# Hybrid S5 state-space and sparse-attention block with squared-ReLU MLP

A Trainium2 kernel in Tile, and a series of changes to it. Each change is traced through the code, then its result is given.

The kernel projects the normalised input with split fp32 matmuls, runs an S5 state-space branch as background steps beside the projections, and then computes three-branch attention per group and query block. The gated branches are projected and added to the residual, kept as transposed rows `X2` and stored in `xD`. The MLP runs as two-by-two block products with seven multiplications each: `H2.run` makes the up rows, `relu2` squares their ReLU and multiplies them by `rs2`, and the `Group` objects feed the down products. TensorE accumulates in PSUM tiles from `S_tile` and `B_tile`, ScalarE and VectorE evacuate them and, with GpSimd, split operands in SBUF, and SP moves data through DRAM tiles such as `sD` and `hD`. Tile orders every read after the write it depends on and gives each tag its slots in the order in which the code writes them.

## The inputs

The reference program's inputs, by name, type and shape:

~~~text
x: float32 [1, 1024, 1024]
norm1_g: float32 [1, 1024]
w_in: float32 [1, 1024, 3864]
ssm_a_re: float32 [1, 32, 64]
ssm_a_im: float32 [1, 32, 64]
ssm_log_dt: float32 [1, 32]
ssm_b_re: float32 [1, 32, 64, 16]
ssm_b_im: float32 [1, 32, 64, 16]
ssm_c_re: float32 [1, 32, 16, 64]
ssm_c_im: float32 [1, 32, 16, 64]
ssm_d: float32 [1, 512]
ssm_w_glu: float32 [1, 512, 512]
ssm_b_glu: float32 [1, 512]
cmp_pe_k: float32 [1, 32, 64]
cmp_pe_v: float32 [1, 32, 64]
cmp_wk1: float32 [1, 2048, 128]
cmp_wk2: float32 [1, 128, 64]
cmp_wv1: float32 [1, 2048, 128]
cmp_wv2: float32 [1, 128, 64]
q_norm_g: float32 [1, 64]
k_norm_g: float32 [1, 3, 64]
w_proj_ssm: float32 [1, 512, 1024]
w_proj_nsa: float32 [1, 512, 1024]
w_out: float32 [1, 1024, 1024]
norm2_g: float32 [1, 1024]
w_up: float32 [1, 1024, 4096]
w_down: float32 [1, 4096, 1024]
~~~

## The kernel

This version passes the check below. Parts that the changes do not touch are left out, as marked.

~~~python
from contextlib import ExitStack
import numpy as np
import concourse.bass as bass
import concourse.tile as tile
from concourse import mybir
from concourse._compat import with_exitstack
F32 = mybir.dt.float32
F32R = mybir.dt.float32r
I32 = mybir.dt.int32
AF = mybir.ActivationFunctionType
ALU = mybir.AluOpType
AX = mybir.AxisListType
PSUM = bass.MemoryType.PSUM
DRAM = bass.MemoryType.DRAM
EPS = 1e-6
NEG = -1e30
MAGIC = 12582912.0
GC = 0.7978845608028654
TWO_PI = 6.283185307179586
CH = 1.2734375
BC = ("u2b", "u3b", "hps", "cps", "ctp", "kp", "ip", "yp", "ktp", "qp", "op", "wT2", "wT3", "wB22", "dnc")
NH = 8
NBC = dict(b=2, c=2)
PERIOD = 6
FILL0, FILL1 = 10.0, 0.41
PB = 9
CY = 4
ATT = dict(op=("o", 1), b=("p", 3), c=("p", 3))
LAG = 2
QSTEP = 4
NP0 = 2
SLOPES = [2.0 ** -(h + 1) for h in range(8)]
@with_exitstack
def hybrid_block(ctx: ExitStack, tc: tile.TileContext, A, out):
    nc = tc.nc
    PE, ACT, DVE, POOL, SP = nc.tensor, nc.scalar, nc.vector, nc.gpsimd, nc.sync
    def pool(name, es=ctx, bufs=1, **kw):
        if kw.get("space") is None:
            kw["reuse_waits"] = "tile"
        return es.enter_context(tc.tile_pool(name=name, bufs=bufs, **kw))
    const = pool("const")
    dram = pool("dram", space=DRAM)
    psS = pool("psS", bufs=2, space=PSUM)
    pses = [ExitStack()]
# ... lines 45 to 51 left out
    def S_tile(name, shape=(128, 1024)):
        return psS.tile(list(shape), F32, tag="S", name=name)
    def B_tile(name, shape=(128, 512)):
        tag = "c" if name in BC else "b"
        tag, n = tags[0].get(name, tags[0].get(tag, (tag, NBC[tag])))
        return psB[0].tile(list(shape), F32, tag=tag, bufs=n, name=name)
    def load(p, name, shape, tag=None):
        t = p.tile(list(shape), F32, name="c_" + name, tag=tag or "c_" + name)
        SP.dma_start(out=t, in_=A[name])
        return t
    def mm3(o, lh, ll, rh, rl, first, last):
        PE.matmul(out=o, lhsT=lh, rhs=rh, start=first, stop=False)
        PE.matmul(out=o, lhsT=lh, rhs=rl, start=False, stop=False)
        PE.matmul(out=o, lhsT=ll, rhs=rh, start=False, stop=last)
    def tt(e, o, a, b, op):
        e.tensor_tensor(out=o, in0=a, in1=b, op=op)
    def mul(e, o, a, b):
        tt(e, o, a, b, ALU.mult)
    def ts(e, o, a, s1, op0, s2=None, op1=None):
        if op1 is None:
            e.tensor_scalar(out=o, in0=a, scalar1=s1, scalar2=None, op0=op0)
        else:
            e.tensor_scalar(out=o, in0=a, scalar1=s1, scalar2=s2, op0=op0, op1=op1)
    def stt(o, a, s, b, op0, op1):
        DVE.scalar_tensor_tensor(out=o, in0=a, scalar=s, in1=b, op0=op0, op1=op1)
    def act(o, i, func=AF.Copy, **kw):
        ACT.activation(out=o, in_=i, func=func, **kw)
    def split(hi, lo, src, lo_eng=None):
        act(hi, src)
        tt(lo_eng or POOL, lo, src, hi.bitcast(F32), ALU.subtract)
    def split_scaled(hi, lo, src, s):
        act(hi, src, scale=s)
        stt(lo, src, s, hi.bitcast(F32), ALU.mult, ALU.subtract)
    def rsqrt(p, dst, a, tag):
        sh = list(a.shape)
        i = p.tile(sh, I32, name=tag + "i")
        t = p.tile(sh, F32, name=tag + "t")
        ts(DVE, i, a.bitcast(I32), 1, ALU.logical_shift_right)
        ts(DVE, i, i, -1.0, ALU.mult, float(0x5F3759DF), ALU.add)
        y = i[:].bitcast(F32)
        for it in range(3):
            mul(DVE, t, y, y)
            stt(t, t, -0.5, a, ALU.mult, ALU.mult)
            stt(dst if it == 2 else y, t, 1.5, y, ALU.add, ALU.mult)
    g1 = load(const, "g1", (128, 8))
    warm = const.tile([128, 1], F32, name="warm")
# ... lines 98 to 103 left out
    rstd = cA.tile([128, 8], F32, name="rstd")
    rbc = cB.tile([128, 1024], F32, name="rbc")
    gates = cA.tile([128, 8, 24], F32, name="gates")
    class Weights:
        def __init__(self, p, size, nr, nh):
            self.p, self.size, self.nr, self.nh = p, size, nr, nh
        def get(self, name, src, lo_eng=None, parts=1):
            n = int(np.prod(src.shape[1:]))
            raw = self.p.tile([128, self.size], F32, tag="wr", bufs=self.nr, name=name + "r")
            h = self.p.tile([128, self.size], F32R, tag="wh", bufs=self.nh, name=name + "h")
            l = self.p.tile([128, self.size], F32R, tag="wl", bufs=self.nh, name=name + "l")
            for i in reversed(range(parts)):
                a = slice(i * n // parts, (i + 1) * n // parts)
                SP.dma_start(out=raw[:, a] if parts > 1 else raw[:, :n], in_=src[:, a] if parts > 1 else src)
                split(h[:, a], l[:, a], raw[:, a], lo_eng)
            if len(src.shape) == 3:
                return tuple(t[:, :n].rearrange("p (a b) -> p a b", a=src.shape[1]) for t in (h, l))
            return h[:, :n], l[:, :n]
    uD = dram.tile([4, 8, 16, 8, 128], F32, name="uD")
    yD = dram.tile([4, 8, 16, 8, 128], F32, name="yD")
    cD = dram.tile([2, 128, 1024], F32, name="cD")
    oD = dram.tile([4, 128, 1024], F32, name="oD")
    xD = dram.tile([8, 128, 1024], F32, name="xD")
    sD = dram.tile([2, 1024], F32, name="sD")
    hD = dram.tile([32, 128, 1024], F32, name="hD")
    pD = dram.tile([8, 128, 1024], F32, name="pD")
    gD = dram.tile([16, 128, 1024], F32, name="gD")
    rU = cA.tile([128, 128], F32, name="rU")
    wes = ExitStack()
    W = Weights(pool("w", wes), 536, 2, NH)
    qkvD = dram.tile([2, 8, 128, 512], F32, name="qkvD")
    p1 = ExitStack()
    hp = pool("hT", p1)
    hTh = [hp.tile([128, 1024], F32R, name=f"hTh{k}") for k in range(8)]
    hTl = [hp.tile([128, 1024], F32R, name=f"hTl{k}") for k in range(8)]
    xp = pool("xs", p1, bufs=2)
    ms6 = [cA.tile([128, 8, 6], F32, name=f"ms6{g}") for g in range(2)]
    kch, kcl = (cA.tile([128, 2, 64], F32R, name=n) for n in ("kch", "kcl"))
    Vc = cA.tile([128, 2, 2, 64], F32R, name="Vc")
    def xtile(name):
        return xp.tile([128, 1024], F32, tag="xs", name=name)
    s5es = ExitStack()
    cp = pool("cmp", s5es)
    sp = pool("s5p", s5es)
    s5 = pool("s5", s5es, bufs=2)
    ups = [S_tile("u0"), S_tile("u1")]
    ups += [(B_tile(f"u{m}a"), B_tile(f"u{m}b")) for m in (2, 3)]
    def ubank(m, half):
        return ups[m][:, half * 512:(half + 1) * 512] if m < 2 else ups[m][half][:, :]
    HALVES = [slice(0, 512), slice(512, 1024)]
    ss = cA.tile([128, 8], F32, name="ss")
    ss2 = cA.tile([128, 2, 8], F32, name="ss2")
    for k in range(8):
        xs = xtile("xs")
        if k:
            wh, wl = W.get("wu", A["wu"][k], DVE)
        for sl in HALVES if k == 0 else [slice(0, 1024)]:
            tc.keep_in_program_order(SP.dma_start(out=xs[:, sl], in_=A["xT"][k * 128:(k + 1) * 128, sl]))
            split_scaled(hTh[k][:, sl], hTl[k][:, sl], xs[:, sl], g1[:, k:k + 1])
            if k + sl.start == 0:
                wh, wl = W.get("wu", A["wu"][k], DVE, NP0)
        for half, m in ([(h, m) for h in range(2) for m in (2, 3, 0, 1)] if k == 0 else [(h, m) for m in (2, 3, 0, 1) for h in range(2)]):
                ms = slice(m * 128, (m + 1) * 128)
                mm3(ubank(m, half), wh[:, ms], wl[:, ms],
                    hTh[k][:, HALVES[half]], hTl[k][:, HALVES[half]], k == 0, k == 7)
    ident = load(cA, "ident", (128, 128))
    smask = load(cA, "smask", (128, 8))
    ar = load(sp, "a_re", (128, 32))
    ai = load(sp, "a_im", (128, 32))
    ldt = load(sp, "log_dt", (128, 32))
    B1 = load(sp, "b1", (128, 32, 16))
    B2 = load(sp, "b2", (128, 32, 16))
    C1 = load(sp, "c1", (128, 32, 16))
    C2 = load(sp, "c2", (128, 32, 16))
    sgn = load(sp, "sgn", (128, 2))
    eD = load(sp, "dsk", (16, 32, 16))
    kidx = load(sp, "kidx", (128, 128))
    hpi = sp.tile([128, 1], F32, name="hpi")
    DVE.memset(hpi, TWO_PI / 4)
    mul(POOL, eD, eD, ident[0:16, None, 0:16].to_broadcast([16, 32, 16]))
    ts(POOL, C1, C1, sgn[:, 0:1], ALU.mult, 1.0, ALU.mult)
    ts(POOL, C2, C2, -1.0, ALU.mult, 1.0, ALU.mult)
    ts(POOL, B2, B2, sgn[:, 1:2], ALU.mult, 1.0, ALU.mult)
    def sm(name):
        return sp.tile([128, 32], F32, name=name)
    def poly(p, r):
        ts(DVE, p, r, 1.0 / 5040, ALU.mult)
        for c in (1.0 / 720, 1.0 / 120, 1.0 / 24, 1.0 / 6, 0.5, 1.0):
            stt(p, p, c, r, ALU.add, ALU.mult)
    e_n, e_r, e_p = sm("e_n"), sm("e_r"), sm("e_p")
    e_i = sp.tile([128, 32], I32, name="e_i")
# ... lines 195 to 239 left out
    Pr = sp.tile([128, 9, 32], F32, name="Pr")
    Pi = sp.tile([128, 9, 32], F32, name="Pi")
    Gr = sp.tile([128, 8, 32], F32, name="Gr")
    Gi = sp.tile([128, 8, 32], F32, name="Gi")
    cx1 = s5.tile([128, 8, 32], F32, tag="p1", bufs=1, name="cx1")
    cx2 = s5.tile([128, 8, 32], F32, tag="p2", bufs=1, name="cx2")
    def cmul(orr, oi, a_r, a_i, b_r, b_i, n):
        x1, x2 = cx1[:, :n, :], cx2[:, :n, :]
        mul(POOL, x1, a_r, b_r)
        mul(POOL, x2, a_i, b_i)
        tt(POOL, orr, x1, x2, ALU.subtract)
        mul(POOL, x1, a_r, b_i)
        mul(POOL, x2, a_i, b_r)
        tt(POOL, oi, x1, x2, ALU.add)
# ... lines 254 to 260 left out
    for a, n in ((1, 1), (2, 2), (4, 4)):
        bb = lambda P: P[:, a:a + 1, :].to_broadcast([128, n, 32])
        cmul(Pr[:, a + 1:a + 1 + n, :], Pi[:, a + 1:a + 1 + n, :], Pr[:, 1:1 + n, :], Pi[:, 1:1 + n, :], bb(Pr), bb(Pi), n)
    fr, fi, den = sm("fr"), sm("fi"), sm("den")
    mul(DVE, den, ar, ar)
    mul(DVE, e_p, ai, ai)
    tt(DVE, den, den, e_p, ALU.add)
    DVE.reciprocal(out=den, in_=den)
    ai_ = Pi[:, 1, :]
    mul(DVE, fr, nr, ar)
# ... lines 271 to 280 left out
    Fr, Fi = sp.tile([128, 8, 32], F32, name="Fr"), sp.tile([128, 8, 32], F32, name="Fi")
    cmul(Fr, Fi, Gr, Gi, fr[:, None, :].to_broadcast([128, 8, 32]), fi[:, None, :].to_broadcast([128, 8, 32]), 8)
    Gr, Gi = Fr, Fi
    def wblock(name):
        return [W.get(name, A[name][j]) for j in range(4)]
    wa = wblock("wc")
    for t in range(8):
        for hf, sl in enumerate(HALVES):
            xt = s5.tile([128, 512], F32, tag=("T", "zz")[hf], name="xt")
            SP.dma_start(out=xt, in_=A["x"][t * 128:(t + 1) * 128, sl])
            act(xt, xt, AF.Square, accum_out=ss2[:, hf, t:t + 1])
    tt(DVE, ss, ss2[:, 0], ss2[:, 1], ALU.add)
    ts(DVE, ss, ss, 1.0 / 1024, ALU.mult, EPS, ALU.add)
    rsqrt(cA, rstd, ss[:], "r1")
    for m in (2, 3, 0, 1):
        uT = xp.tile([128, 8, 128], F32, tag="xs", name="uT")
        for half in range(2):
# ... lines 298 to 302 left out
                DVE.tensor_copy(out=dst, in_=src)
        SP.dma_start(out=uD[m].rearrange("s c g k -> (c g) s k"), in_=uT)
    gl = cA.tile([128, 8, 24], F32, name="gl")
    def spread():
        for hf, sl in enumerate(HALVES):
            ps = B_tile("pj")
            for t in range(4):
                PE.matmul(out=ps[:, t * 128:(t + 1) * 128], lhsT=rstd[:, 4 * hf + t:4 * hf + t + 1].to_broadcast([128, 128]), rhs=ident,
                          start=True, stop=True)
            act(rbc[:, sl], ps)
        rs = xp.tile([128, 128, 8], F32, tag="xs", name="rs")
        mul(DVE, rs, rbc[:].rearrange("p (k s) -> p k s", s=8), smask[:, None, :].to_broadcast([128, 128, 8]))
        DVE.tensor_reduce(out=rU, in_=rs, axis=AX.X, op=ALU.add)
    def proj_tok(ws, g, c0):
        n = 268 if g == 0 else 256
        na, j0 = (4, 0) if c0 == 0 else (2, 4)
        for t in range(8):
            ps = B_tile("pj")
            o = ps[:, :n]
            sl = slice(t * 128, (t + 1) * 128)
            for k in range(8):
                h, l = ws[k // 2]
                PE.matmul(out=o, lhsT=hTh[k][:, sl], rhs=h[:, k % 2, :], start=k == 0, stop=False)
                PE.matmul(out=o, lhsT=hTl[k][:, sl], rhs=h[:, k % 2, :], start=False, stop=False)
                PE.matmul(out=o, lhsT=hTh[k][:, sl], rhs=l[:, k % 2, :], start=False, stop=k == 7)
            rw = xp.tile([128, 256], F32, tag="rw", bufs=4, name="rw")
            act(rw, ps[:, 0:256], scale=rstd[:, t:t + 1])
            SP.dma_start(out=qkvD[g, t, :, c0:c0 + 256], in_=rw)
            if g == 0:
                j = 0 if c0 == 0 else 12
                ts(DVE, gl[:, t, j:j + 12], ps[:, 256:268], rstd[:, t:t + 1], ALU.mult)
            sq = xp.tile([128, 4, 64], F32, tag="sq", bufs=2, name="sq")
            act(sq[:, 0:na, :], rw[:, 0:na * 64].rearrange("p (a d) -> p a d", a=na), AF.Square)
            DVE.tensor_reduce(out=ms6[g][:, t, j0:j0 + na], in_=sq[:, 0:na, :], axis=AX.X, op=ALU.add)
            yield 1
    def proj_gate(ws):
        for m in range(16):
            w, ws = ws, gate_weights(m + 1) if m < 15 else None
            if m == 14:
                wlast.append(wblock("wq1"))
            for half, sl in enumerate(HALVES):
                ps = B_tile("gt")
                for k in range(8):
                    h, l = w[k // 4]
                    mm3(ps, h[:, k % 4, :], l[:, k % 4, :], hTh[k][:, sl], hTl[k][:, sl], k == 0, k == 7)
                gt = xp.tile([128, 512], F32, tag="gt", bufs=2, name="gt")
                mul(DVE, gt, ps, rbc[:, sl])
                SP.dma_start(out=gD[m][:, sl], in_=gt)
                yield 1
    def gate_weights(m):
        return [W.get("wm", A["wm"][m][:, 4 * i:4 * i + 4, :]) for i in range(2)]
    def proj_cmp(ws):
        for j in range(2):
            ps = S_tile("ck")
            js = slice(j * 128, (j + 1) * 128)
            for half in range(2):
                for k in range(8):
                    h, l = ws[k // 2]
                    mm3(ps[:, HALVES[half]], h[:, k % 2, js], l[:, k % 2, js],
                        hTh[k][:, HALVES[half]], hTl[k][:, HALVES[half]], k == 0, k == 7)
                yield 2 * j
            if j == 0:
                spread()
                yield 4
            cT = xtile("cT")
            mul(DVE, cT, ps, rbc)
            SP.dma_start(out=cD[j], in_=cT)
            stored.append(j)
            if j == 0:
                active.insert(0, cmp_all())
    def cmp_stage(j, nm):
        w1 = [xtile("w1")[:].rearrange("p (a b) -> p a b", a=8) for _ in range(2)]
        for hf in range(2):
            SP.dma_start(out=w1[hf], in_=A["w1" + nm][:, 8 * hf:8 * hf + 8, :])
        w2 = load(cp, "w2" + nm, (128, 64), tag="w2")
        pe = load(cp, "pe" + nm, (128, 16), tag="pe")
        ct = cp.tile([128, 2, 1024], F32, tag="ct", name="ct")
        src = cD[j].rearrange("(g d) t -> d g t", g=2)
# ... lines 381 to 384 left out
        cv = ct[:].rearrange("p g (n i a) -> p g n i a", i=8, a=2)[:, :, :, :, 0]
        hps = B_tile("hps", (128, 2, 64))
        for i in range(16):
            if i % 8 == 0:
# ... lines 389 to 393 left out
        y = cp.tile([128, 2, 63], F32, name="cy")
        w = cp.tile([128, 2, 63], F32, name="cw")
        hid = cp.tile([128, 2, 64], F32, name="hid")
# ... lines 397 to 416 left out
        kc = cp.tile([64, 2, 64], F32, name="kc")
        kd = cp.tile([64, 2, 2, 64], F32, name="ckd")
        kq = kd[:, :, 0, :]
        kr = cp.tile([64, 2], F32, name="kr")
# ... lines 421 to 433 left out
    NB = 4
    def s5_batch(gb):
        gs = slice(gb * NB, gb * NB + NB)
        CW = NB * 128
        def st(tag, name, n=CW, bufs=2):
            return s5.tile([128, n], F32, tag=tag, name=name, bufs=bufs)
        def v3(t):
            return t[:].rearrange("p (g x) -> p g x", g=NB)
        def v4(t):
            return t[:].rearrange("p (g x c) -> p g x c", g=NB, c=16)
        def pw(P, a, n):
            return P[:, a:a + n, gs].rearrange("p t g -> p g t")[:, :, :, None].to_broadcast([128, NB, n, 16])
        def cc(M, n):
            return M[:, gs, None, :].to_broadcast([128, NB, n, 16])
        def gg(g):
            return slice(g * 128, (g + 1) * 128)
# ... lines 450 to 477 left out
        T = st("T", "T")
# ... lines 479 to 484 left out
        kz = s5.tile([16, NB, 256], F32, tag="kz", bufs=1, name="kz")
# ... lines 486 to 530 left out
    def prep(g, K):
        kvp = kvps[g]
        def rows(hf):
            r = ac.tile([128, 4, 256], F32, tag="rk", name="rk")
# ... lines 535 to 537 left out
        kh = [kvp.tile([128, 1024], F32R, name=f"kh{b}") for b in range(2)]
        kl = [kvp.tile([128, 1024], F32R, name=f"kl{b}") for b in range(2)]
        vs = [kvp.tile([128, 8, 2, 64], F32R, name=f"vs{b}") for b in range(2)]
# ... lines 541 to 545 left out
        for hf in range(2):
# ... lines 547 to 550 left out
            for b in range(2):
                kd = ac.tile([128, 4, 2, 64], F32, tag="kd", bufs=1, name="kd")
# ... lines 553 to 566 left out
        def __init__(self, t):
            self.t, self.n = t, 0
        def tile(self, shape, dt, name):
            n = shape[1] * shape[2]
            self.n += n
            return self.t[:, self.n - n:self.n].bitcast(dt).rearrange("p (a b) -> p a b", a=shape[1])
    rs6s = [None, None]
    def scales(g, p, tp):
        rs6s[g] = p.tile([128, 8, 6], F32, name=f"rs6{g}")
        mm, rr = (tp.tile([128, 8, 6], F32, name=n) for n in ("m6", "rr6"))
# ... lines 577 to 597 left out
                    active.remove(a)
    for _ in range(3):
        next(active[0])
    for nm, g, c0 in (("wkv0", None, None), ("wq0", 0, 256), ("wkv1", 0, 0), ("wm", 1, 256)):
        wn = None
        for st in proj_cmp(wa) if g is None else proj_tok(wa, g, c0):
            wn = wn or (wblock(nm) if nm != "wm" else gate_weights(0))
            bg(st)
        wa = wn
        if (g, c0) == (0, 0):
            act(gl, gl, AF.Tanh, scale=0.5)
            ts(DVE, gates, gl, 0.5, ALU.mult, 0.5, ALU.add)
            scales(0, cA, Parts(xtile("sc")))
    wlast = []
    for st in proj_gate(wa):
        bg(st)
    wa = wlast.pop()
    class Ring:
        def __init__(self, pw, p, nraw, npc):
            self.pw, self.p, self.nraw, self.npc = pw, p, nraw, npc
        def raw(self, src):
            t = self.p.tile([128, 512], F32, tag="raw", bufs=self.nraw, name="raw")
            SP.dma_start(out=t, in_=src)
            return t
        def piece(self, t):
            l = self.pw.tile([128, 512], F32R, tag="wl", bufs=self.npc, name="wl")
            h = self.pw.tile([128, 512], F32R, tag="wh", bufs=self.npc, name="wh")
            split(h, l, t)
            return h, l
        def blocks(self, t):
            return tuple(a[:].rearrange("p (k m) -> p k m", k=4) for a in self.piece(t))
        def weights(self, src):
            return self.blocks(self.raw(src))
        def comb(self, x, y, op, e=POOL):
            t = self.p.tile([128, 512], F32, tag="sum", bufs=2, name="sum")
            tt(e, t, x, y, op)
            return t
    def half(a, i):
        return a[:, 4 * i:4 * i + 4, :]
    def mm512(o, w, xh, xl, first, last):
        for k in range(4):
            mm3(o, w[0][:, k, :], w[1][:, k, :], xh[k], xl[k], first and k == 0, last and k == 3)
    def glu_fill():
        hbg = glp.tile([128, 4], F32, name="hbg")
        SP.dma_start(out=hbg, in_=A["bglu"])
        ts(DVE, hbg, hbg, 0.5, ALU.mult)
        ring = Ring(glp, glp, 1, 2)
        def rows(p, name, n):
            return ([p.tile([128, 512], F32R, tag=name + "h", bufs=n, name=name + "h") for _ in range(n)],
                    [p.tile([128, 512], F32R, tag=name + "l", bufs=n, name=name + "l") for _ in range(n)])
        def g_tile(name):
            return glp.tile([128, 512], F32, tag="t", bufs=2, name=name)
# ... lines 650 to 656 left out
        for hf, sl in enumerate(HALVES):
# ... lines 658 to 666 left out
            for m in range(4):
# ... lines 668 to 671 left out
                sg, yf = g_tile("sg"), glp.tile([128, 512], F32, tag="yf", name="yf")
# ... lines 673 to 707 left out
    def fill_early():
        if early[0]:
            early[0] -= 1
            next(fill)
    def scores(ps, q, kh, kl, c0, w):
        parts = [(0, w)] if w <= 512 else [(0, w // 2), (512, w // 2)]
        for p, (o, n) in enumerate(parts):
# ... lines 715 to 722 left out
    def unit_scores(g, i, K):
        rs6, kh, kl = rs6s[g], K["kh"], K["kl"]
        qd = ac.tile([128, 4, 2, 64], F32, tag="qd", bufs=1, name="qd")
        mul(POOL, qd, rqs.pop((g, i))[:].rearrange("p (h d) -> p h d", h=4)[:, :, None, :].to_broadcast([128, 4, 2, 64]),
            rs6[:, i, 0:4][:, :, None, None].to_broadcast([128, 4, 2, 64]))
        qp = S_tile("qp")[:, 0:512].rearrange("p (a b) -> p a b", a=4)
        for h in range(4):
            PE.transpose(out=qp[:, h, :], in_=qd[:, h].rearrange("p a d -> p (a d)"), identity=ident)
        qT = ac.tile([128, 4, 128], F32R, tag="qT", bufs=2, name="qT")
        act(qT, qp, scale=gq)
        stt(qT[64:128], qp[64:128], gq[64:128], qT[64:128].bitcast(F32), ALU.mult, ALU.subtract)
        yield
        w = 128 * (i + 1)
        ww = min(w, 640)
        sums = pp.tile([128, 3, 4], F32, tag="sums", bufs=3, name="sums")
        mx = pp.tile([128, 3, 4], F32, tag="mx", bufs=3, name="mx")
        rs = pp.tile([128, 3, 4], F32, tag="rs", bufs=3, name="rs")
        pts = []
        st = dict(g=g, i=i, K=K, w=w, ww=ww, sums=sums, pts=pts)
        for h in range(4):
            yield st
            nsl = -SLOPES[g * 4 + h]
            pS = pp.tile([128, 1024], F32, tag="pS", bufs=PB, name="pS")
            pW = pp.tile([128, 704], F32, tag="pW", bufs=PB, name="pW")
            def soft(dst, ps, bias, b):
                DVE.tensor_tensor_reduce(out=dst, in0=ps, in1=bias, scale=nsl, scalar=3e38, op0=ALU.add, op1=ALU.min,
                                         accum_out=mx[:, b, h:h + 1])
                act(dst, dst, AF.Exp, scale=-1.0, bias=mx[:, b, h:h + 1], accum_out=sums[:, b, h:h + 1])
            ps = S_tile("sS")
            f, fb = scores(ps, qT[:, h, :], kh[0], kl[0], 0, w)
            soft(fb(pS, 0), f(ps), fb(cb, 1024 - w), 1)
            ps = S_tile("sW")
            f, fb = scores(ps, qT[:, h, :], kh[1], kl[1], w - ww, ww)
            PE.matmul(out=ps[:, 960:1024], lhsT=qT[:, h, :], rhs=kch[:, g, :], start=True, stop=False)
            PE.matmul(out=ps[:, 960:1024], lhsT=qT[:, h, :], rhs=kcl[:, g, :], start=False, stop=True)
            soft(fb(pW, 0), f(ps), fb(wb, 640 - ww), 2)
            soft(pW[:, 640:704], ps[:, 960:1024], mb[:, 56 - 8 * i:120 - 8 * i], 0)
            pts.append((pS, pW))
            if h % 2:
                hs = slice(h - 1, h + 1)
                DVE.reciprocal(out=rs[:, :, hs], in_=sums[:, :, hs])
                mul(DVE, rs[:, :, hs], rs[:, :, hs], gates[:, i].rearrange("p (b h) -> p b h", b=3)[:, :, g * 4 + h - 1:g * 4 + h + 1])
                if i == 0:
                    ts(DVE, rs[:, 0, hs], rs[:, 0, hs], cval, ALU.mult)
                for j in (h - 1, h):
                    for dst, b in ((pts[j][0][:, 0:w], 1), (pts[j][1][:, 0:ww], 2), (pts[j][1][:, 640:704], 0)):
                        ts(POOL, dst, dst, rs[:, b, j:j + 1], ALU.mult, 1.0, ALU.mult)
        yield st
    def unit_values(st):
        g, i, w, ww, sums, pts = (st[k] for k in ("g", "i", "w", "ww", "sums", "pts"))
        vs = st["K"]["vs"]
        op = B_tile("op", (128, 4, 128))
        jobs = [(0, kb * 128, 128, vs[0][:, kb]) for kb in range(i + 1)]
        jobs += [(1, kb * 128, 128, vs[1][:, (w - ww) // 128 + kb]) for kb in range(ww // 128)]
        jobs += [(1, 640, 64, Vc[:, g])]
        def value(n, ph, pl):
            kn, v = jobs[n][2:]
            vv = v.rearrange("p a d -> p (a d)")
            PE.matmul(out=op, lhsT=vv, rhs=ph, start=n == 0, stop=n == len(jobs) - 1)
            if kn == 128:
                PE.matmul(out=op, lhsT=vv, rhs=pl, start=False, stop=False)
        todo = []
        for n, (which, c0, kn, v) in enumerate(jobs):
            yield
            tp = B_tile("ptp", (128, 4, 128))
            for h in range(4):
                PE.transpose(out=tp[0:kn, h, :], in_=pts[h][which][:, c0:c0 + kn], identity=ident)
            ph = pp.tile([128, 4, 128], F32R, tag="ph", bufs=3, name="ph")
            pl = pp.tile([128, 4, 128], F32R, tag="pl", bufs=3, name="pl") if kn == 128 else ph[64:128]
            act(ph[0:kn], tp[0:kn])
            tt(DVE, pl, tp[0:kn], ph[0:kn].bitcast(F32), ALU.subtract)
            todo.append((n, ph, pl))
            if len(todo) > LAG:
                value(*todo.pop(0))
        for t in todo:
            value(*t)
        ot = pp.tile([128, 2, 128], F32, tag="ot", bufs=2, name="ot")
        opv = op[:].rearrange("p (a b) q -> p a b q", b=2)
        act(ot[0:64], opv[64:128, :, 0, :])
        act(ot[64:128], opv[0:64, :, 1, :])
        tt(DVE, ot[0:64], opv[0:64, :, 0, :], ot[0:64], ALU.add)
        tt(DVE, ot[64:128], opv[64:128, :, 1, :], ot[64:128], ALU.add)
        SP.dma_start(out=oD[2 * g:2 * g + 2, :, i * 128:(i + 1) * 128].rearrange("a p t -> p a t"), in_=ot)
    due = [0.0, 0.0]
    def step_fill():
        due[0] += due[1]
        while due[0] >= 1:
            due[0] -= 1
            next(fill, None)
    def interleave(va, na, vb, nb):
        last = None
        ia = 0
        for ib in range(nb):
            next(vb, None)
            step_fill()
            while va is not None and ia < na and ia * nb <= ib * na:
                last = next(va)
                ia += 1
        for _ in vb:
            pass
        while va is not None and ia < na:
            last = next(va)
            ia += 1
        return last
    order = [(0, i) for i in range(8)] + [(1, i) for i in range(7, -1, -1)]
    rqs = {}
    def load_q(n):
        g, i = order[n]
        rqs[order[n]] = ac.tile([128, 256], F32, tag="rq", bufs=3, name="rq")
        SP.dma_start(out=rqs[order[n]], in_=qkvD[g, i, :, 0:256])
# ... lines 833 to 838 left out
    def prep_step():
        steps[0] += 1
        if steps[0] == QSTEP:
            next(va)
        return next(pk, 0) == 0
    prep_step()
# ... lines 845 to 858 left out
    for _ in range(5):
        st = next(va)
    for n, (g, i) in enumerate(order):
        nb = i + 1 + min(i + 1, 5) + 1
        due[1] = (FILL0 - FILL1 * nb) / (nb + 1)
        if g == 0 and i >= 3:
            next(pk, None)
            next(pk, None)
        if n + 2 < 16:
            load_q(n + 2)
        va = unit_scores(*order[n + 1], Ks[order[n + 1][0]]) if n + 1 < 16 else None
        vb = unit_values(st)
        st = interleave(va, 6, vb, nb + 1)
    for _ in fill:
        pass
    at.close()
# ... lines 875 to 877 left out
    big = pool("big")
    ring = Ring(pool("pieces"), pool("raws"), 5, 5)
    tmp = pool("tmp")
    nbig = [0]
    def op_tile(name):
        return big.tile([128, 512], F32R, tag="B", bufs=40, name=name)
    def wd_tile(name):
        return big.tile([128, 512], F32R, tag="W", bufs=16, name=name)
    def big_tile(name):
        nbig[0] += 1
        return (wd_tile if 16 <= (nbig[0] - 1) % 56 < 32 else op_tile)(name)
    def big_rows(name, n):
        hl = [([big_tile(name + "h") for _ in range(2)], [big_tile(name + "l") for _ in range(2)]) for _ in range(n)]
        return [a for a, _ in hl], [b for _, b in hl]
    def T_tile(name):
        return tmp.tile([128, 1024], F32, tag="t", bufs=3, name=name)
    NRM = "T1"
    class Winograd:
        NAMES = ["B11", "T2", "B21", "T3", "T1", "B22", "T4"]
# ... lines 897 to 904 left out
        def operands(self, k, xa, xb, names, s3=POOL, s4=POOL):
            a1, a2, b1, b2 = xa[:, 0:512], xa[:, 512:1024], xb[:, 0:512], xb[:, 512:1024]
            for n in names:
                if n == "T2":
                    tt(s3, a2, b2, a2, ALU.subtract)
                    tt(DVE, a1, a2, a1, ALU.add)
                x = {"B11": a1, "T2": a1, "B21": b1, "T3": a2, "T1": a2, "B22": b2, "T4": b1}[n]
                split(self.h[n][k], self.l[n][k], x, lo_eng=DVE)
                if n == "B21":
                    tt(s4, b1, b1, a1, ALU.subtract)
                if n == "T3":
                    tt(DVE, a2, b2, a1, ALU.subtract)
# ... lines 917 to 930 left out
        def first(self, ws):
# ... lines 932 to 935 left out
            return ps
        def run(self, w0, w1, r0, r1, ahead={}, first=None):
            pc = self.pieces(w0, w1, first is None)
            c11, c12, c21, c22 = r0[:, 0:512], r0[:, 512:1024], r1[:, 0:512], r1[:, 512:1024]
            def prod(n):
                w = next(pc)
                if n in ahead:
                    ahead[n]()
                ps = B_tile("w" + n)
                mm512(ps, w, self.h[n], self.l[n], True, True)
                return ps
            def add(o, ps, x):
                tt(DVE, o, ps, x, ALU.add)
            act(c11, prod("B11") if first is None else first)
            add(c22, prod("T2"), c11)
            add(c11, prod("B21"), c11)
            add(c21, prod("T3"), c22)
            ps = prod("T1")
            add(c12, ps, c22)
            add(c22, ps, c21)
            add(c12, prod("B22"), c12)
            add(c21, prod("T4"), c21)
    t1es = ExitStack()
    t1p = pool("t1", t1es, side="right")
    PAIRS = [0, 4, 1, 5, 2, 6, 3, 7]
# ... lines 961 to 969 left out
    for m0 in (0, 4):
        ws = []
        for hf in (1, 0):
            sl = HALVES[hf]
            for m in range(m0, m0 + 4):
                if hf:
                    ws.append(ring.blocks(wpn.pop(0) if wpn else ring.raw(A["wpn"][m])))
                pa = t1p.tile([128, 512], F32, tag="pa", bufs=4, name="pa")
                SP.dma_start(out=pa, in_=pD[m][:, sl])
                gb = t1p.tile([128, 512], F32, tag="gb", bufs=4, name="gb")
# ... lines 980 to 989 left out
    X2 = {m: x2p.tile([128, 1024], F32, name=f"x2{m}") for m in PAIRS}
    H2 = Winograd()
    sq = x2p.tile([128, 1024], F32, name="sq")
    ones = x2p.tile([128, 128], F32, name="ones")
    POOL.memset(ones, 1.0)
    g2 = load(x2p, "g2", (128, 8))
    NG = 16
    H2.alloc(3)
    for n, m in enumerate(PAIRS):
        SP.dma_start(out=X2[m], in_=A["xT"][m * 128:(m + 1) * 128, :])
        w = [ring.weights(half(A["wo"][m], i)) for i in range(2)]
        if n % 2:
            ps = [B_tile("wo") for _ in range(2)]
        else:
            s_ = S_tile("wo")
            ps = [s_[:, sl] for sl in HALVES]
        for i, hf in ((0, 1), (1, 1), (0, 0), (1, 0)) if n == 0 else ((0, 1), (0, 0), (1, 1), (1, 0)):
            mm512(ps[hf], w[i], [t[hf] for t in Mh[4 * i:4 * i + 4]], [t[hf] for t in Ml[4 * i:4 * i + 4]], i == 0, i == 1)
        for hf in (1, 0):
            o, sl = X2[m], HALVES[hf]
            stt(o[:, sl], ps[hf], 0.5, o[:, sl], ALU.mult, ALU.add)
            SP.dma_start(out=xD[m][:, sl], in_=o[:, sl])
            if m == 0:
                act(sq[:, sl], o[:, sl], AF.Square)
            else:
                x2q = x2p.tile([128, 512], F32, tag="T", bufs=2, name="x2q")
                act(x2q, o[:, sl], AF.Square)
                tt(DVE, sq[:, sl], sq[:, sl], x2q, ALU.add)
            act(o[:, sl], o[:, sl], scale=g2[:, m:m + 1])
        if m == 3:
            H2.operands(3, X2[3], X2[7], H2.NAMES[:1])
        elif m > 3:
            H2.operands(m - 4, X2[m - 4], X2[m], H2.NAMES[m == 7:3])
    pre = H2.first([A["wup"][j] for j in range(4)])
    H2.alloc(4)
    for n in H2.NAMES[3:]:
        for k in range(4):
            H2.operands(k, X2[k], X2[k + 4], [n], DVE, DVE)
    r = [T_tile("rr") for _ in range(2)]
    def norm():
        with tc.high_priority():
            for sl in HALVES:
                ps = B_tile("nrm")
                PE.matmul(out=ps, lhsT=ones, rhs=sq[:, sl], start=True, stop=True)
                ts(DVE, sq[0:1, sl], ps[0:1, :], 1.0 / 1024, ALU.mult, EPS, ALU.add)
            SP.dma_start(out=sD[0:1, :], in_=sq[0:1, :])
    H2.run(A["wup"][0], A["wup"][NG], r[0], r[1], {NRM: norm}, pre[0])
    x2es.close()
    mles = ExitStack()
    mlp = pool("mlp", mles, side="right")
    def u_tiles(name):
        return T_tile(name), mlp.tile([128, 1024], F32, tag="u", bufs=3, name=name)
    def quarters(xa, xb):
        return xa[:, 0:512], xa[:, 512:1024], xb[:, 0:512], xb[:, 512:1024]
    def relu2(j, r):
        for c, t in enumerate(r):
            for sl in [slice(0, 1024)] if j < NG - 3 else HALVES:
                act(t[:, sl], t[:, sl], AF.Relu)
                act(t[:, sl], t[:, sl], AF.Square)
                mul(DVE, t[:, sl], t[:, sl], rs2[:, sl])
            if j < NG - 3:
                SP.dma_start(out=hD[j + c * NG], in_=t)
    def up(j, ahead={}):
        r = u_tiles("rr")
        H2.run(A["wup"][j], A["wup"][j + NG], r[0], r[1], ahead, pre[j] if j < 4 else None)
        relu2(j, r)
        if j >= NG - 3:
            groups[0].x[j - NG + 3] = quarters(*r)
    class Group:
        def __init__(self, js):
            self.js, self.h, self.l, self.x = js, {}, {}, [None] * 4
        def weights(self):
            self.w = [[None] * 4 for _ in self.js]
            for i, c, dh in ((0, 0, 0), (1, 0, 1), (3, 1, 0), (2, 1, 1)):
                for k, f in enumerate(self.js):
                    self.w[k][i] = wd_tile("wd").bitcast(F32)
                    SP.dma_start(out=self.w[k][i], in_=A["wdn"][(f + c * NG) * 128:(f + c * NG + 1) * 128, HALVES[dh]])
        def load(self, k):
            f = self.js[k]
            if k < 3:
                xa, xb = u_tiles("ru")
                SP.dma_start(out=xa, in_=hD[f])
                SP.dma_start(out=xb, in_=hD[f + NG])
                self.x[k] = quarters(xa, xb)
            else:
                self.x[k] = [ring.raw(hD[f + c * NG][:, sl]) for c in range(2) for sl in HALVES]
        def operand(self, n, ks=range(4)):
            if n not in self.h:
                hl = [(op_tile(n + "h"), op_tile(n + "l")) for _ in range(4)]
                self.h[n], self.l[n] = [a for a, _ in hl], [a for _, a in hl]
            for k in ks:
                a1, a2, b1, b2 = self.x[k]
                if n == "T2":
                    tt(DVE, a2, b2, a2, ALU.subtract)
                    tt(DVE, a1, a2, a1, ALU.add)
                if n == "T1":
                    tt(DVE, a2, b2, a1, ALU.subtract)
                if n == "T4":
                    tt(DVE, a1, a1, b1, ALU.subtract)
                x = {"B11": a1, "T2": a1, "B21": b1, "T3": a2, "T1": a2, "B22": b2, "T4": a1}[n]
                split(self.h[n][k], self.l[n][k], x, lo_eng=DVE)
        def piece(self, n, k):
            a11, a21, a22, a12 = self.w[k]
            if n == "T2":
                tt(DVE, a21, a21, a22, ALU.add)
                tt(DVE, a11, a21, a11, ALU.subtract)
            if n == "T3":
                return ring.piece(ring.comb(a22, a11, ALU.subtract, DVE))
            if n == "B22":
                tt(DVE, a12, a11, a12, ALU.subtract)
            return ring.piece({"B11": a11, "T2": a11, "B21": a12, "T1": a21, "B22": a12, "T4": a22}[n])
    ORDER = ["B11", "T2", "T3", "T1", "B21", "B22", "T4"]
    groups = [Group([13, 14, 15, 0])] + [Group(list(range(j, j + 4))) for j in (1, 5, 9)]
    def ahead(q):
# ... lines 1104 to 1109 left out
        if n == 6 and g + 1 < len(groups):
            for k in range(4):
                groups[g + 1].load(k)
    rs2 = mlp.tile([128, 1024], F32, name="rs2")
    SP.dma_start(out=rs2, in_=sD[0].partition_broadcast(128))
    def inverse():
        for i in range(8):
            q = rs2[:, i * 128:(i + 1) * 128]
            DVE.reciprocal(out=q, in_=q)
    r0 = r
    r = u_tiles("rr")
    H2.run(A["wup"][1], A["wup"][NG + 1], r[0], r[1], {"T1": inverse}, pre[1])
    relu2(0, r0)
    relu2(1, r)
    for j in range(2, NG - 1):
        up(j)
        if j == 6:
            acc = {}
            for q, mo, hf in (("11", 0, 0), ("22", 4, 1), ("3", 0, 1), ("4", 4, 0)):
                acc[q] = [mlp.tile([128, 1024], F32, name=f"acc{q}{i}") for i in range(2)]
                for i in range(2):
                    SP.dma_start(out=acc[q][i][:].rearrange("p (a t) -> p a t", a=2),
                                 in_=xD[mo + 2 * i:mo + 2 * i + 2].rearrange("a p t -> p a t")[:, :, HALVES[hf]])
                    if q in "34":
                        tt(DVE, acc[q][i], acc["22"][i], acc[q][i], ALU.subtract)
    def early(n):
        groups[0].operand(ORDER[n], (0, 1))
    up(NG - 1, dict(zip(H2.NAMES[2:], (groups[0].weights, lambda: early(0), lambda: early(1), lambda: early(2), lambda: groups[0].load(3)))))
    for n in range(3):
        groups[0].operand(ORDER[n], (2, 3))
    def store(m, hf, o):
        SP.dma_start(out=out[m * 128:(m + 1) * 128, HALVES[hf]], in_=o)
    TO = dict(B11=["11", "22"], T2=["22"], B21=["11"], T3=["3", "22"], T1=["4", "22"], B22=["3"], T4=["4"])
    for p in range(7 * len(groups)):
# ... lines 1144 to 1181 left out
def layouts(inp):
# ... lines 1183 to 1232 left out
    r["cbias"] = np.where(d >= 0, -d, NEG).astype(f32)
    d = p + 512 - np.arange(640)[None]
    r["wbias"] = np.where((d >= 0) & (d < 512), -d, NEG).astype(f32)
    d = p + 865 - 16 * np.arange(120)[None]
    r["mbias"] = np.where(d >= 0, -d, NEG).astype(f32)
    r["cval"] = (p >= 31).astype(f32)
    hs = np.ones((2, 6), f32)
    for h in range(8):
        hs[h // 4, h % 4] = 0.125 / SLOPES[h]
    r["hsc"] = np.broadcast_to(hs, (128, 2, 6))
    r["bglu"] = f["ssm_b_glu"][0][perm].reshape(4, 128).T
    def mblocks(a):
        nk, nm = a.shape[0] // 128, a.shape[1] // 128
        return a.reshape(nk, 128, nm, 128).transpose(2, 1, 0, 3)
    r["wglu"] = mblocks(f["ssm_w_glu"][0][perm][:, perm])
    r["wps"], r["wpn"] = mblocks(f["w_proj_ssm"][0][perm]), mblocks(f["w_proj_nsa"][0])
    r["wm"] = mblocks(w[:, 1816:])
    r["wo"] = mblocks(f["w_out"][0])
    r["wup"] = mblocks(f["w_up"][0])
    r["wdn"] = f["w_down"][0]
    r["g2"] = f["norm2_g"][0].reshape(8, 128).T
    r["ident"] = np.eye(128, dtype=f32)
    r["smask"] = np.repeat(np.eye(8, dtype=f32), 16, axis=0)
    return {k: np.ascontiguousarray(v) for k, v in r.items()}
def kernel(**inputs):
    import concourse.bacc as _bacc
    from concourse.bass_utils import run_bass_kernel_spmd as _run
    arrays = layouts(inputs)
    nc = _bacc.Bacc("TRN2", target_bir_lowering=False, num_devices=1)
    A = {}
    feed = {}
    for name, a in arrays.items():
        feed[f"in_{name}"] = a
        A[name] = nc.dram_tensor(f"in_{name}", a.shape, mybir.dt.from_np(a.dtype), kind="ExternalInput").ap()
    out = nc.dram_tensor("out_0", (1024, 1024), F32, kind="ExternalOutput").ap()
    with tile.TileContext(nc, schedule_with_timeline_sim=True) as tc:
        hybrid_block(tc, A, out)
    r = _run(nc, [feed], core_ids=[0])
    return np.ascontiguousarray(np.asarray(r.results[0]["out_0"]).T)[None]
~~~

## The check

Each version is built for the chip and then run in the instruction-level simulator with its race detector on. The run must end, and the outputs must be finite and agree with the reference within bounds. A version can fail by a data race (a PSUM bank conflict among them), a semaphore race, a deadlock, NaN or inf, wrong values, a read of memory that it has not written, or a refusal by the build. The simulator fills memory that was never written with NaN and refuses most reads of bytes that still belong to an earlier tile. Tile gives a tile its slot at its first write; tiles of one tag take their slots in the order in which the code first writes them, while other ready work may be reordered; a deadlock over slots is found when the kernel is built.

## Change 1, to the kernel above

~~~diff
--- before.py
+++ after.py
@@ -1110,18 +1110,16 @@
         if n == 6 and g + 1 < len(groups):
             for k in range(4):
                 groups[g + 1].load(k)
-    rs2 = mlp.tile([128, 1024], F32, name="rs2")
-    SP.dma_start(out=rs2, in_=sD[0].partition_broadcast(128))
-    def inverse():
-        for i in range(8):
-            q = rs2[:, i * 128:(i + 1) * 128]
-            DVE.reciprocal(out=q, in_=q)
-    r0 = r
-    r = u_tiles("rr")
-    H2.run(A["wup"][1], A["wup"][NG + 1], r[0], r[1], {"T1": inverse}, pre[1])
-    relu2(0, r0)
-    relu2(1, r)
-    for j in range(2, NG - 1):
+    with tc.high_priority():
+        n2 = mlp.tile([128, 8], F32, name="n2")
+        SP.dma_start(out=n2, in_=sD[0].rearrange("(p a) -> p a", a=8))
+        ts(DVE, n2, n2, 1.0 / 1024, ALU.mult, EPS, ALU.add)
+        DVE.reciprocal(out=n2, in_=n2)
+        SP.dma_start(out=sD[1].rearrange("(p a) -> p a", a=8), in_=n2)
+        rs2 = mlp.tile([128, 1024], F32, name="rs2")
+        SP.dma_start(out=rs2, in_=sD[1].partition_broadcast(128))
+    relu2(0, r)
+    for j in range(1, NG - 1):
         up(j)
         if j == 6:
             acc = {}
~~~

The change replaces the interleaved start of the up loop, where `inverse` ran inside the second product, with a high-priority block that scales, offsets and inverts `sD[0]` in `n2` and broadcasts it through `sD[1]` to `rs2`. Two things are to be checked: whether the factor 1/1024 and `EPS` are applied exactly once between `sq` and `rs2`, and whether `rs2` reads `sD[1]` only after `n2` is stored.

`norm` runs `ts(DVE, sq[0:1, sl], ps[0:1, :], 1.0 / 1024, ALU.mult, EPS, ALU.add)` on each half before `SP.dma_start(out=sD[0:1, :], in_=sq[0:1, :])`. With S the sum of squares of a token that the `ones` matmul leaves in `ps`, `sD[0]` holds v = S/1024 + EPS. The diff does not touch `norm`. The new block loads `sD[0]` into `n2`, and `ts(DVE, n2, n2, 1.0 / 1024, ALU.mult, EPS, ALU.add)` turns v into v/1024 + EPS. Factor and offset are both applied twice.

The store of `n2` writes `sD[1]` and the load of `rs2` reads `sD[1]`. Both name the tile `sD`, so Tile makes the load wait for the store, and a raised priority removes no dependence. This place holds.

`rs2` is therefore 1/(v/1024 + EPS) = 1024/(v + 0.001024) where 1/v is needed, close to 1024 times too large for v well above 0.001. `relu2` multiplies every hidden row by `rs2` and the down products are linear in those rows, so the MLP term enters `out` scaled about a thousandfold.

Verdict: it gives wrong values.

Result: the version gave wrong values.

~~~text
output 0 (1, 1024, 1024): relative error 1.021e+03 (under 2e-2 is asked for); farthest at (0, 791, 328): -445397.96875 for -434.46343994140625
~~~

## Change 2, to the kernel above

~~~diff
--- before.py
+++ after.py
@@ -22,7 +22,7 @@
 NH = 8
 NBC = dict(b=2, c=2)
 PERIOD = 6
-FILL0, FILL1 = 10.0, 0.41
+FILL = 0.55
 PB = 9
 CY = 4
 ATT = dict(op=("o", 1), b=("p", 3), c=("p", 3))
@@ -628,9 +628,9 @@
             return tuple(a[:].rearrange("p (k m) -> p k m", k=4) for a in self.piece(t))
         def weights(self, src):
             return self.blocks(self.raw(src))
-        def comb(self, x, y, op, e=POOL):
+        def comb(self, x, y, op):
             t = self.p.tile([128, 512], F32, tag="sum", bufs=2, name="sum")
-            tt(e, t, x, y, op)
+            tt(POOL, t, x, y, op)
             return t
     def half(a, i):
         return a[:, 4 * i:4 * i + 4, :]
@@ -803,7 +803,7 @@
         tt(DVE, ot[0:64], opv[0:64, :, 0, :], ot[0:64], ALU.add)
         tt(DVE, ot[64:128], opv[64:128, :, 1, :], ot[64:128], ALU.add)
         SP.dma_start(out=oD[2 * g:2 * g + 2, :, i * 128:(i + 1) * 128].rearrange("a p t -> p a t"), in_=ot)
-    due = [0.0, 0.0]
+    due = [0.0, FILL]
     def step_fill():
         due[0] += due[1]
         while due[0] >= 1:
@@ -859,8 +859,7 @@
     for _ in range(5):
         st = next(va)
     for n, (g, i) in enumerate(order):
-        nb = i + 1 + min(i + 1, 5) + 1
-        due[1] = (FILL0 - FILL1 * nb) / (nb + 1)
+        due[1] = FILL if n < 14 else 1.0
         if g == 0 and i >= 3:
             next(pk, None)
             next(pk, None)
@@ -868,7 +867,7 @@
             load_q(n + 2)
         va = unit_scores(*order[n + 1], Ks[order[n + 1][0]]) if n + 1 < 16 else None
         vb = unit_values(st)
-        st = interleave(va, 6, vb, nb + 1)
+        st = interleave(va, 6, vb, i + 1 + min(i + 1, 5) + 2)
     for _ in fill:
         pass
     at.close()
@@ -1031,7 +1030,7 @@
             for sl in HALVES:
                 ps = B_tile("nrm")
                 PE.matmul(out=ps, lhsT=ones, rhs=sq[:, sl], start=True, stop=True)
-                ts(DVE, sq[0:1, sl], ps[0:1, :], 1.0 / 1024, ALU.mult, EPS, ALU.add)
+                act(sq[0:1, sl], ps[0:1, :])
             SP.dma_start(out=sD[0:1, :], in_=sq[0:1, :])
     H2.run(A["wup"][0], A["wup"][NG], r[0], r[1], {NRM: norm}, pre[0])
     x2es.close()
@@ -1043,9 +1042,8 @@
         return xa[:, 0:512], xa[:, 512:1024], xb[:, 0:512], xb[:, 512:1024]
     def relu2(j, r):
         for c, t in enumerate(r):
-            for sl in [slice(0, 1024)] if j < NG - 3 else HALVES:
-                act(t[:, sl], t[:, sl], AF.Relu)
-                act(t[:, sl], t[:, sl], AF.Square)
+            for sl in HALVES:
+                stt(t[:, sl], t[:, sl], 0.0, t[:, sl], ALU.max, ALU.mult)
                 mul(DVE, t[:, sl], t[:, sl], rs2[:, sl])
             if j < NG - 3:
                 SP.dma_start(out=hD[j + c * NG], in_=t)
@@ -1091,12 +1089,12 @@
         def piece(self, n, k):
             a11, a21, a22, a12 = self.w[k]
             if n == "T2":
-                tt(DVE, a21, a21, a22, ALU.add)
-                tt(DVE, a11, a21, a11, ALU.subtract)
+                tt(POOL, a21, a21, a22, ALU.add)
+                tt(POOL, a11, a21, a11, ALU.subtract)
             if n == "T3":
-                return ring.piece(ring.comb(a22, a11, ALU.subtract, DVE))
+                return ring.piece(ring.comb(a22, a11, ALU.subtract))
             if n == "B22":
-                tt(DVE, a12, a11, a12, ALU.subtract)
+                tt(POOL, a12, a11, a12, ALU.subtract)
             return ring.piece({"B11": a11, "T2": a11, "B21": a12, "T1": a21, "B22": a12, "T4": a22}[n])
     ORDER = ["B11", "T2", "T3", "T1", "B21", "B22", "T4"]
     groups = [Group([13, 14, 15, 0])] + [Group(list(range(j, j + 4))) for j in (1, 5, 9)]
@@ -1110,18 +1108,16 @@
         if n == 6 and g + 1 < len(groups):
             for k in range(4):
                 groups[g + 1].load(k)
-    rs2 = mlp.tile([128, 1024], F32, name="rs2")
-    SP.dma_start(out=rs2, in_=sD[0].partition_broadcast(128))
-    def inverse():
-        for i in range(8):
-            q = rs2[:, i * 128:(i + 1) * 128]
-            DVE.reciprocal(out=q, in_=q)
-    r0 = r
-    r = u_tiles("rr")
-    H2.run(A["wup"][1], A["wup"][NG + 1], r[0], r[1], {"T1": inverse}, pre[1])
-    relu2(0, r0)
-    relu2(1, r)
-    for j in range(2, NG - 1):
+    with tc.high_priority():
+        n2 = mlp.tile([128, 8], F32, name="n2")
+        SP.dma_start(out=n2, in_=sD[0].rearrange("(p a) -> p a", a=8))
+        ts(DVE, n2, n2, 1.0 / 1024, ALU.mult, EPS, ALU.add)
+        DVE.reciprocal(out=n2, in_=n2)
+        SP.dma_start(out=sD[1].rearrange("(p a) -> p a", a=8), in_=n2)
+        rs2 = mlp.tile([128, 1024], F32, name="rs2")
+        SP.dma_start(out=rs2, in_=sD[1].partition_broadcast(128))
+    relu2(0, r)
+    for j in range(1, NG - 1):
         up(j)
         if j == 6:
             acc = {}
~~~

The change sets fixed fill rates, moves `relu2` to VectorE and weight combinations to GpSimd, and moves the norm's scale, offset and reciprocal from `norm` and `inverse` into `n2`. Two things are to be checked: whether `rs2` holds the reciprocal of the mean square plus `EPS`, applied once, and whether the in-place GpSimd combinations in `piece` finish before their results are split.

`norm` now copies with `act(sq[0:1, sl], ps[0:1, :])`, so `sD[0]` receives the plain sum S of each token. `n2` loads it as 128 by 8 values, one `ts` makes S/1024 + EPS, one `DVE.reciprocal` inverts it, and `sD[1]` carries it to `rs2`. Load and store both use "(p a) -> p a", so token order is kept. Each step reads the tile the step before wrote, and Tile makes it wait. Factor, offset and reciprocal occur once each, and `stt` in `relu2` gives max(t, 0) times t before `rs2` multiplies it.

The operands of `piece` come from `wd_tile`, in SBUF, which GpSimd can reach. For "T2", `a21` is written and then read for `a11`. The Trainium skill, "GPSIMD Engine Reference", gives each core its own 16 partitions in such an operation, and Tile records the dependence as well. `ring.piece` calls `split`, whose `act(hi, src)` reads the combined tile and waits for GpSimd.

The rate in `due` decides how often `step_fill` takes a step from `fill`; 0.55 and 1.0 lie between the 0.28 and 2.19 that the old formula gave for `i` = 7 and `i` = 0, and `for _ in fill:` drains the rest before `at.close()`.

Verdict: it passes the check.

Result: the version passed the check.

## Change 3, on top of change 2

~~~diff
--- before.py
+++ after.py
@@ -1108,16 +1108,18 @@
         if n == 6 and g + 1 < len(groups):
             for k in range(4):
                 groups[g + 1].load(k)
-    with tc.high_priority():
-        n2 = mlp.tile([128, 8], F32, name="n2")
-        SP.dma_start(out=n2, in_=sD[0].rearrange("(p a) -> p a", a=8))
-        ts(DVE, n2, n2, 1.0 / 1024, ALU.mult, EPS, ALU.add)
-        DVE.reciprocal(out=n2, in_=n2)
-        SP.dma_start(out=sD[1].rearrange("(p a) -> p a", a=8), in_=n2)
-        rs2 = mlp.tile([128, 1024], F32, name="rs2")
-        SP.dma_start(out=rs2, in_=sD[1].partition_broadcast(128))
-    relu2(0, r)
-    for j in range(1, NG - 1):
+    rs2 = mlp.tile([128, 1024], F32, name="rs2")
+    SP.dma_start(out=rs2, in_=sD[0].partition_broadcast(128))
+    def inverse():
+        for i in range(8):
+            q = rs2[:, i * 128:(i + 1) * 128]
+            DVE.reciprocal(out=q, in_=q)
+    r0 = r
+    r = u_tiles("rr")
+    H2.run(A["wup"][1], A["wup"][NG + 1], r[0], r[1], {"T1": inverse}, pre[1])
+    relu2(0, r0)
+    relu2(1, r)
+    for j in range(2, NG - 1):
         up(j)
         if j == 6:
             acc = {}
~~~

The change removes the `n2` chain, broadcasts `sD[0]` directly to `rs2`, inverts it in `inverse` during the second up product, and delays `relu2(0, r0)` until after that product. Two things are to be checked: whether the two `rr` pairs held open together fit the slots of tags `t` and `u`, and whether `sD[0]` holds the mean square plus `EPS` when `inverse` takes its reciprocal.

`r0` is the pair from `r = [T_tile("rr") for _ in range(2)]`, two tiles of tag `t`. `u_tiles("rr")` adds one `T_tile` and one `mlp` tile of tag `u`. While the second product runs, tag `t` holds 2 + 1 = 3 of its 3 slots and tag `u` 1 of 3. `relu2(0, r0)` stores its pair to `hD` before `up(2)` asks for the next pair, so the slots suffice.

In the version it starts from, `norm` writes `act(sq[0:1, sl], ps[0:1, :])`, a plain copy, and stores that row to `sD[0]`. The value there is S, the sum over 1024 features. The scaling and the offset stood in `ts(DVE, n2, n2, 1.0 / 1024, ALU.mult, EPS, ALU.add)`, which the diff deletes. `rs2` now loads S, and `inverse` applies only `DVE.reciprocal(out=q, in_=q)`.

So `rs2` is 1/S where 1/(S/1024 + EPS) is needed, about 1024 times too small. `relu2` multiplies every hidden row by it, and the MLP term almost vanishes from `out`.

Verdict: it gives wrong values.

Result: the version gave wrong values.

~~~text
output 0 (1, 1024, 1024): relative error 9.976e-01 (under 2e-2 is asked for); farthest at (0, 791, 328): 0.08148077875375748 for -434.46343994140625
~~~

## Change 4, to the kernel above

~~~diff
--- before.py
+++ after.py
@@ -1043,9 +1043,8 @@
         return xa[:, 0:512], xa[:, 512:1024], xb[:, 0:512], xb[:, 512:1024]
     def relu2(j, r):
         for c, t in enumerate(r):
-            for sl in [slice(0, 1024)] if j < NG - 3 else HALVES:
-                act(t[:, sl], t[:, sl], AF.Relu)
-                act(t[:, sl], t[:, sl], AF.Square)
+            for sl in HALVES:
+                stt(t[:, sl], t[:, sl], 0.0, t[:, sl], ALU.max, ALU.mult)
                 mul(DVE, t[:, sl], t[:, sl], rs2[:, sl])
             if j < NG - 3:
                 SP.dma_start(out=hD[j + c * NG], in_=t)
@@ -1091,12 +1090,12 @@
         def piece(self, n, k):
             a11, a21, a22, a12 = self.w[k]
             if n == "T2":
-                tt(DVE, a21, a21, a22, ALU.add)
-                tt(DVE, a11, a21, a11, ALU.subtract)
+                tt(POOL, a21, a21, a22, ALU.add)
+                tt(POOL, a11, a21, a11, ALU.subtract)
             if n == "T3":
-                return ring.piece(ring.comb(a22, a11, ALU.subtract, DVE))
+                return ring.piece(ring.comb(a22, a11, ALU.subtract))
             if n == "B22":
-                tt(DVE, a12, a11, a12, ALU.subtract)
+                tt(POOL, a12, a11, a12, ALU.subtract)
             return ring.piece({"B11": a11, "T2": a11, "B21": a12, "T1": a21, "B22": a12, "T4": a22}[n])
     ORDER = ["B11", "T2", "T3", "T1", "B21", "B22", "T4"]
     groups = [Group([13, 14, 15, 0])] + [Group(list(range(j, j + 4))) for j in (1, 5, 9)]
~~~

The change computes the squared ReLU in `relu2` with one VectorE `stt` per half instead of two ScalarE activations, and moves the weight combinations of `piece` to GpSimd. Two things are to be checked: whether the in-place `stt` yields the squared ReLU on both halves before `rs2` is applied and `hD` stored, and whether the combined `a21`, `a11` and `a12` are complete before `ring.piece` reads them.

`stt(t[:, sl], t[:, sl], 0.0, t[:, sl], ALU.max, ALU.mult)` computes max(t, 0) times t, which is t squared for positive t and zero otherwise. `HALVES` covers columns 0 to 511 and 512 to 1023, the whole tile. Inputs and output are the same slice; the hazard in the Trainium skill, "VectorE: DVE Perf Modes", concerns partial overlap in single-source operations and does not apply. `mul` by `rs2` reads what `stt` wrote, and the store to `hD` reads all of `t`, so Tile makes it wait for both halves. For j from 13 up, `quarters` hands on the same tiles, and later reads carry the same dependence.

The operands of `piece` are `wd_tile` tiles in SBUF, which GpSimd can access. For "T2", `a21` is written before the line that forms `a11` from it, and Tile tracks that read. `ring.piece` calls `split`; its `act(hi, src)` on ScalarE reads the combined tile and waits for GpSimd, as it does for the `sum` tile of `comb`. In `ORDER`, "B21" precedes "B22", so `a12` is split unmodified before it is overwritten.

Verdict: it passes the check.

Result: the version passed the check.
